# A change to a kernel

A Trainium2 kernel in raw Bass. Each change is traced through the code before it is run; then its result is given, and at the end why.

## The inputs

From the reference program:

~~~python
D_MODEL = 1024
BATCH = 1
SEQ = 256
DEPTH = 1
SSM_EXPAND = 2
D_INNER = SSM_EXPAND * D_MODEL
SSM_HEAD_DIM = 64
SSM_HEADS = D_INNER // SSM_HEAD_DIM
SSM_GROUPS = 4
SSM_STATE = 128
SSM_CONV = 4
SSM_CHUNK = 128
D_CONV = D_INNER + 2 * SSM_GROUPS * SSM_STATE
ATT_HEADS = 16
ATT_HEAD_DIM = 64
ATT_KV_GROUPS = 4
ATT_HPG = ATT_HEADS // ATT_KV_GROUPS
ATT_WIDTH = ATT_HEADS * ATT_HEAD_DIM
KV_WIDTH = ATT_KV_GROUPS * ATT_HEAD_DIM
CMP_BLOCK = 32
CMP_STRIDE = 16
CMP_HIDDEN = 256
SLC_BLOCK = 64
SLC_TOPK = 16
WINDOW = 512
ATT_Q_BLOCK = 64
FORCE_BONUS = 1000.0
N_BRANCH = 2
EPS = 1e-6
NEG_INF = -1e30
IN_SIZES = (D_INNER, D_CONV, SSM_HEADS, ATT_WIDTH, 6 * KV_WIDTH, 3 * ATT_HEADS, ATT_WIDTH, N_BRANCH * D_MODEL)
IN_SPLITS = tuple(int(v) for v in np.cumsum(IN_SIZES)[:-1])
IN_TOTAL = int(sum(IN_SIZES))
kernel_name = 'hybrid_ssd_nsa_griffin_block'
_drawn_inputs = setup_inputs
def setup_inputs(seed: int = 0) -> dict:
    key = jax.random.key(seed)
    ks = jax.random.split(key, 24)
    nl = DEPTH
    def nrm(k, shape, sd):
        return jax.random.normal(k, shape, jnp.float32) * sd
    dt0 = jnp.exp(jax.random.uniform(ks[9], (nl, SSM_HEADS), jnp.float32, math.log(1e-3), math.log(1e-1)))
    fan_cmp = CMP_BLOCK * ATT_HEAD_DIM
    return {
        'x': nrm(ks[0], (BATCH, SEQ, D_MODEL), 1.0),
        'c': nrm(ks[1], (BATCH, D_MODEL), 1.0),
        'w_ada': nrm(ks[2], (nl, D_MODEL, 3 * D_MODEL), 0.5 * D_MODEL ** -0.5),
        'b_ada': nrm(ks[3], (nl, 3 * D_MODEL), 0.01),
        'g_pre': 1.0 + nrm(ks[4], (nl, D_MODEL), 0.05),
        'g_post': 1.0 + nrm(ks[5], (nl, D_MODEL), 0.05),
        'w_in': nrm(ks[6], (nl, D_MODEL, IN_TOTAL), D_MODEL ** -0.5),
        'conv_w': nrm(ks[7], (nl, SSM_CONV, D_CONV), SSM_CONV ** -0.5),
        'conv_b': nrm(ks[8], (nl, D_CONV), 0.01),
        'dt_bias': dt0 + jnp.log(-jnp.expm1(-dt0)),
        'a_log': jnp.log(jax.random.uniform(ks[10], (nl, SSM_HEADS), jnp.float32, 1.0, 16.0)),
        'd_skip': 1.0 + nrm(ks[11], (nl, SSM_HEADS), 0.1),
        'g_ssm_norm': 1.0 + nrm(ks[12], (nl, D_INNER), 0.05),
        'w_ssm_out': nrm(ks[13], (nl, D_INNER, D_MODEL), D_INNER ** -0.5),
        'cmp_pos_k': nrm(ks[14], (nl, CMP_BLOCK, ATT_HEAD_DIM), 0.1),
        'cmp_w1_k': nrm(ks[15], (nl, fan_cmp, CMP_HIDDEN), fan_cmp ** -0.5),
        'cmp_w2_k': nrm(ks[16], (nl, CMP_HIDDEN, ATT_HEAD_DIM), CMP_HIDDEN ** -0.5),
        'cmp_pos_v': nrm(ks[17], (nl, CMP_BLOCK, ATT_HEAD_DIM), 0.1),
        'cmp_w1_v': nrm(ks[18], (nl, fan_cmp, CMP_HIDDEN), fan_cmp ** -0.5),
        'cmp_w2_v': nrm(ks[19], (nl, CMP_HIDDEN, ATT_HEAD_DIM), CMP_HIDDEN ** -0.5),
        'w_nsa_out': nrm(ks[20], (nl, ATT_WIDTH, D_MODEL), ATT_WIDTH ** -0.5),
        'w_out': nrm(ks[21], (nl, D_MODEL, D_MODEL), D_MODEL ** -0.5),
    }
def setup_inputs(seed=0):
    import zlib
    import numpy as np
    out = dict(_drawn_inputs(seed))
    spreads = {}
    factors = {'b_ada': 4.38,
     'conv_b': 8.0,
     'd_skip': 2.923,
     'g_ssm_norm': 2.891,
     'cmp_pos_k': 64.0,
     'cmp_pos_v': 6.157,
     'cmp_w1_k': 5.192,
     'cmp_w2_k': 5.071}
    for name, (base, spread) in spreads.items():
        noise = np.random.default_rng([zlib.crc32(name.encode()), seed]).standard_normal(out[name].shape)
        drawn = base * np.exp(spread * noise) if base else spread * noise
        out[name] = jnp.asarray(drawn.astype(out[name].dtype))
    for name, factor in factors.items():
        out[name] = (out[name] * factor).astype(out[name].dtype)
    return out
~~~

## The kernel

This version passes the check below. Parts that the changes do not touch are left out, as marked.

~~~python
import math
import numpy as np
import concourse.bass as bass
from concourse import mybir
P = 128
SEQ, D_MODEL = 256, 1024
D_INNER, SSM_HEADS, HEAD_DIM, SSM_GROUPS, STATE, CHUNK = 2048, 32, 64, 4, 128, 128
ATT_HEADS, KV_GROUPS, HPG = 16, 4, 4
CMP_BLOCK, CMP_STRIDE, CMP_HIDDEN = 32, 16, 256
N_CMP = (SEQ - CMP_BLOCK) // CMP_STRIDE + 1
EPS = 1e-6
NEG = -1e30
KT = D_MODEL // P
# ... lines 14 to 16 left out
TPG = 4
# ... lines 18 to 29 left out
def weight_units():
    units = [("dtg", 0, 0)]
    units += [("b", j, 0) for j in range(4)] + [("c", j, 0) for j in range(4)]
    for g in range(SSM_GROUPS):
        units += [("x", TPG * g + j, 0) for j in range(TPG)] + [("z", TPG * g + j, 0) for j in range(TPG)]
    units += [("kc", j, 0) for j in range(2)] + [("vc", j, 0) for j in range(2)]
# ... lines 36 to 50 stand in the diff
        after.setdefault(u, []).extend(steps)
    put(2, ("dtT", 0))
    put(6, ("acs", 0))
# ... lines 54 to 56 left out
    for g in range(SSM_GROUPS):
# ... lines 58 to 61 left out
        put(b + 3, ("st", g))
        put(b + 4, ("y", 4 * g), ("y", 4 * g + 1), ("seg", 2 * g + 1))
        put(b + 5, ("ea", 2 * g + 1))
# ... lines 65 to 73 stand in the diff
    put(54, ("hidT", 1))
    put(55, ("kcp", 0))
# ... lines 76 to 114 stand in the diff
    HAPPENS[_s] = _seen.get(_s[0], 0)
    _seen[_s[0]] = HAPPENS[_s] + 1
    if _s[0] in T_STEPS:
        for _n in range(2 if _s[0] == "pt" else 1):
            T_IDX[_s + (_n,)] = len(T_IDX)
    if _s[0] in ("seg", "sc"):
        S_IDX[_s] = len(S_IDX)
    if _s[0] in ("y", "pv"):
        Y_IDX[_s] = len(Y_IDX)
TH_IDX, _pending = {}, None
for _kind, _j, _part in UNITS:
    if _part != LAST_PART.get(_kind, 0):
        continue
    if _kind in CONV or _pending:
# ... lines 129 to 131 left out
    if _kind in CONV:
        _pending = (_kind, _j)
    elif _kind in ("z", "za", "w1k", "w1v"):
        TH_IDX[(_kind, _j)] = len(TH_IDX)
# ... lines 136 to 139 left out
for _name, _n in (("c", KT), ("conv_w", 96), ("conv_b", 24), ("dt_bias", 1), ("g_pre", 8), ("g_post", 8), ("b_ada", 24),
                  ("g_ssm", 16), ("d_skip", 16), ("a_log", SSM_HEADS), ("pos_k", 32), ("pos_v", 32),
                  ("w2k", 256), ("w2v", 128)):
    _par(_name, _n)
CST = {}
# ... lines 145 to 155 stand in the diff
    def place(name, shape, dt, at=None):
        size = (int(np.prod(shape[1:])) * (2 if dt == bf16 else 4) + 63) // 64 * 64
        off = cursor[0] if at is None else at
        if at is None:
            cursor[0] += size
        return nc.alloc_sbuf_tensor_at(name, shape, dt, offset=off)
# ... lines 162 to 164 left out
    RAW = place("w_raw", [P, RAW_SLOTS, 1024], f32)
# ... lines 166 to 168 left out
    CS = place("consts", [P, CST["end"][1]], f32)
    IDB = place("ident_bf16", [P, P], bf16)
    MSL = place("mask_sl_bf16", [P, P], bf16)
    MQK = place("mask_qk_bf16", [P, P], bf16)
# ... lines 173 to 178 stand in the diff
    F0 = place("dt_gate_T", [P, SEQ], f32)
# ... lines 180 to 197 left out
    q_at = cursor[0]
# ... lines 199 to 202 left out
    over_at = cursor[0]
    kb = 1024
    assert over_at + 48 * kb <= 229344, over_at
    ADA = place("w_ada_shift_scale", [P, KT, 2048], f32, at=z_at)
    XT = place("x_T", [P, KT, SEQ], f32, at=over_at)
# ... lines 208 to 243 left out
    ALQ = place("alibi_q", [P, ATT_HEADS * SEQ], bf16, at=over_at + 36 * kb)
    ALK = place("alibi_k", [P, 2, SEQ], bf16, at=over_at + 47 * kb)
# ... lines 246 to 248 left out
    MH = place("merged_hi", [P, 8, SEQ], f32r, at=z_at)
# ... lines 250 to 260 stand in the diff
        return PR[:, a + lo:(b if hi is None else a + hi)]
    def cst(name, lo=0, hi=None):
        a, b = CST[name]
# ... lines 264 to 267 left out
    YB = [nc.alloc_psum_tensor(f"y{i}", [P, 512], f32) for i in range(2)]
    sems = {}
    def sem(name):
        if name not in sems:
            sems[name] = nc.alloc_semaphore(name)
# ... lines 273 to 280 stand in the diff
        for n in ("g_free", "t_full", "t_free", "s_full", "s_free", "y_full", "y_free"))
    consts_made, zeros = sem("consts_made"), sem("zeros")
    cw_ready, sqx_done, ssx_full, varx_done, rx_done, ada_full, rows_done, modT_full, h_f32, h_hi, h_ready = map(
        sem, ("cw_ready", "sqx", "ssx_full", "varx", "rx", "ada_full", "rows", "modT_full", "h_f32", "h_hi_done", "h_ready"))
    abs_done, dt_exp, dt_u, dt_ln, a_exp, gate_tanh, adt_done, hi4_done, cols_ready = map(
        sem, ("abs", "dt_exp", "dt_u", "dt_ln", "a_exp", "gate_tanh", "adt", "hi4", "cols_ready"))
    conv_acc, th_full, gated = map(sem, ("conv_acc_s", "th_full", "gated"))
    xds_done, mv_done, ce_done, ypre_done, ysq_done, rn_done, ynf_done, ynh_done, yn_done = map(
        sem, ("xds", "mv", "ce", "ypre", "ysq", "rn", "ynf", "ynh", "yn"))
    mm_done = [sem("mm0"), sem("mm1")]
# ... lines 291 to 298 stand in the diff
    def conv_src(kind, j):
# ... lines 300 to 302 left out
    def wait_small_full(eng, key):
        eng.wait_ge(t_full[T_IDX[key] % 2], T_IDX[key] // 2 + 1)
    def wait_small_out(eng, key):
        eng.wait_ge(t_free[T_IDX[key] % 2], T_IDX[key] // 2 + 1)
# ... lines 307 to 322 left out
    def wait_y_full(eng, key):
        eng.wait_ge(y_full[Y_IDX[key] % 2], Y_IDX[key] // 2 + 1)
    def wait_y_out(eng, key):
        eng.wait_ge(y_free[Y_IDX[key] % 2], Y_IDX[key] // 2 + 1)
    def finished_tile(u):
        kind, j, part = UNITS[u]
        return (kind, j) if part == LAST_PART.get(kind, 0) else None
    def compress_blocks(eng, e, b):
# ... lines 331 to 333 left out
        for g in range(KV_GROUPS):
            rows = slice(64 * (g % 2), 64 * (g % 2) + 64)
            kv = KVC[rows, 2 * b + g // 2, :].rearrange("p (j r n) -> p n r j", r=8, n=2)
            for n in range(2):
                for half in range(2):
                    r = PR[rows, pos + 16 * half + n:pos + 16 * half + 16:2].unsqueeze(2).to_broadcast([64, 8, N_CMP])
                    e.tensor_tensor(BLK[64 * n:64 * n + 64, b, 8 * half:8 * half + 8, N_CMP * g:N_CMP * (g + 1)],
                                    kv[:, n, :, half:half + N_CMP], r, ALU.add).then_inc(blk_done[b], 1)
                    if b:
                        eng.wait_ge(blk_done[b], 4 * g + 2 * n + half + 1)
# ... lines 344 to 356 stand in the diff
                        sp.wait_ge(lo_ready, SPLIT_IDX[v] + 1)
# ... lines 358 to 372 stand in the diff
                sp.dma_start(out[:, m, :], OUT[:, m, :]).then_inc(out_done, 16)
            sp.wait_ge(out_done, 8 * 16)
        @block.tensor
        def _(pe):
            ident = cst("ident")
            pe.wait_ge(cst_in_s, 16)
            pe.wait_ge(sqx_done, 1)
            for k in range(KT):
                last = nc.tensor.matmul(YB[0][:, 0:SEQ], cst("ones"), SQX[:, k, :], start=(k == 0), stop=(k == KT - 1))
            last.then_inc(ssx_full, 1)
            pe.wait_ge(par_in_s, 16)
# ... lines 384 to 390 left out
            pe.wait_ge(zeros, 1)
# ... lines 392 to 398 stand in the diff
                    pe.wait_ge(t_free[n % 2], n // 2)
                return TB[n % 2]
            def end_small(ins, key):
                ins.then_inc(t_full[T_IDX[key] % 2], 1)
# ... lines 403 to 408 stand in the diff
                    wait_tile_out(pe, tiles[tile - 2])
                raw = RAW[:, u % RAW_SLOTS, :]
                if kind in NATIVE:
                    b = 0 if kind == "w1k" else 1
                    pe.wait_ge(w_in[u % RAW_SLOTS], 16 * (u // RAW_SLOTS + 1))
# ... lines 414 to 419 left out
                    last.then_inc(native_mm, 1)
                    return
                n = SPLIT_IDX[u]
                if kind == "ssm":
                    hi, lo, k0, parts = YNH, YNL, 8 * part, 2
                    if j == 0:
# ... lines 426 to 433 stand in the diff
                    hi, lo, k0, parts = HH, HL, 0, 1
# ... lines 435 to 440 stand in the diff
                    w_lo = WL[:, n % LO_SLOTS, P * k:P * k + P]
                    first, end = (k == 0 and part == 0), (k == KT - 1 and part == parts - 1)
# ... lines 443 to 446 left out
            for step in STEPS:
# ... lines 448 to 450 left out
                elif what == "dtT":
# ... lines 452 to 454 left out
                    for c in range(2):
                        last = nc.tensor.transpose(bank[:, P * c:P * c + P], F0[:, P * c:P * c + P], ident)
                    end_small(last, key)
                elif what == "acs":
# ... lines 459 to 464 stand in the diff
                    last = nc.tensor.matmul(bank[:, 256:256 + SSM_HEADS], cst("tri_strict"), ADT4[:, 0, 0, :],
                                            start=True, stop=True)
                    end_small(last, key)
                elif what == "bt":
                    key = step + (0,)
                    bank = begin_small(key)
                    pe.wait_ge(gated, TH_IDX[("b", 3)] + 1)
# ... lines 472 to 547 left out
                        last = nc.tensor.matmul(bank[:, 0:SEQ], cst("ones"), SQ[:, t, :], start=(t == 0), stop=(t == TPG - 1))
# ... lines 549 to 637 left out
                elif what == "pv":
                    n = Y_IDX[step]
                    bank = YB[n % 2]
                    if n >= 2:
# ... lines 642 to 647 stand in the diff
                        wait_small_out(pe, ("pt", h, 0))
                        wait_small_out(pe, ("pt", h, 1))
                    nc.tensor.matmul(bank[:, 0:SEQ], VC[:, g, i % 2, :], PCT[:, g, :], start=True, stop=False,
                                     skip_group_check=True)
                    for b in range(2):
                        for kt in range(2):
                            for k in range(2):
                                src = PT[:, k, b, 0:SEQ] if kt == 0 else PT[:, k, b, SEQ:SEQ + P]
# ... lines 656 to 675 stand in the diff
                elif what == "osq":
                    if i == 0:
                        wait_y_out(pe, ("pv", 6))
                        wait_y_out(pe, ("pv", 7))
                    wait_tile_out(pe, ("out", i))
                    last = nc.tensor.matmul(YB[0][:, 0:SEQ], cst("ones"), SQO[:, i % 2, :], start=(i == 0), stop=(i == 7))
                    last.then_inc(osq_full, 1)
        @block.scalar
        def _(act):
            def split_hi(n):
                u = SPLIT_UNITS[n]
                act.wait_ge(w_in[u % RAW_SLOTS], 16 * (u // RAW_SLOTS + 1))
                if n >= HI_SLOTS:
                    act.wait_ge(unit_mm, n - HI_SLOTS + 1)
                nc.scalar.copy(WH[:, n % HI_SLOTS, :], RAW[:, u % RAW_SLOTS, :]).then_inc(hi_ready, 1)
# ... lines 691 to 696 left out
            def read_out(tile):
# ... lines 698 to 743 left out
                elif kind == "nsa":
                    act.wait_ge(mf_done, j + 1)
                    nc.scalar.copy(MH[:, j, :], MTMP[:, j % 2, 1, :]).then_inc(mh_done, 1)
                elif kind == "out":
                    nc.scalar.copy(OUT[:, j, :], bank)
                    if j >= 2:
                        act.wait_ge(osq_full, j - 1)
                    nc.scalar.activation(SQO[:, j % 2, :], bank, ACT.Square).then_inc(g_free[t % 2], 1)
            act.wait_ge(x_in, 16)
            nc.scalar.activation(SQX[:], XT[:], ACT.Square).then_inc(sqx_done, 1)
            act.wait_ge(par_in_s, 16)
# ... lines 755 to 760 stand in the diff
                nc.scalar.copy(ROWS[32 * j:32 * j + 1, :], SB[0][32 * j:32 * j + 1, :]).then_inc(rows_done, 1)
# ... lines 762 to 779 stand in the diff
                    read_out(done)
                elif what == "dtT":
                    wait_small_full(act, key)
                    nc.scalar.copy(DTT[:], bank[:, 0:2 * P].rearrange("p (c f) -> p c f", c=2)).then_inc(release, 1)
# ... lines 784 to 813 left out
                elif what == "ea":
# ... lines 815 to 817 left out
                    nc.scalar.activation(EA[:].rearrange("p j l -> p (j l)"), bank[:, :], ACT.Exp).then_inc(release, 1)
                elif what == "ysq":
                    act.wait_ge(ypre_done, TPG * (i + 1))
                    if i >= 1:
                        wait_small_full(act, ("ssq", i - 1, 0))
                    nc.scalar.activation(SQ[:], Z[:, TPG * i:TPG * (i + 1), :], ACT.Square).then_inc(ysq_done, 1)
# ... lines 824 to 830 stand in the diff
                    wait_small_full(act, key)
                    if i == 0:
                        nc.scalar.mul(HIDK[:].rearrange("p k n -> p (k n)"), bank[:, 0:120], 0.5).then_inc(release, 1)
                    else:
                        act.wait_ge(zeros, 2)
# ... lines 836 to 838 left out
                        last.then_inc(release, 1)
# ... lines 840 to 843 left out
                elif what == "vcp":
                    wait_small_full(act, key)
                    act.wait_ge(zeros, 3)
                    for hh in range(4):
                        rows = slice(32 * hh, 32 * hh + 32)
                        last = nc.scalar.copy(VC[rows, :, hh // 2, 64 * (hh % 2):64 * (hh % 2) + 64],
                                              bank[rows, 0:256].rearrange("p (g d) -> p g d", g=KV_GROUPS))
                    last.then_inc(release, 1)
                elif what == "vt":
                    wait_small_full(act, key)
                    nc.scalar.copy(V[:, i, :, :, :].rearrange("p k g d -> p (k g d)"), bank[:, :]).then_inc(release, 1)
                elif what == "cs":
                    act.wait_ge(cs_sub, 1)
                    nc.scalar.activation(CSW[:], CSW[:], ACT.Exp).then_inc(cs_exp, 1)
# ... lines 858 to 865 stand in the diff
                        act.wait_ge(max_done, 2 * i + qt + 1)
# ... lines 867 to 872 left out
                elif what == "pt":
                    wait_small_full(act, key)
                    if i >= 2:
                        wait_y_full(act, ("pv", i // 2 - 1))
                    nc.scalar.copy(PT[:, i % 2, :, 0:SEQ], bank[:, :].rearrange("p (b q) -> p b q", b=2)).then_inc(release, 1)
# ... lines 878 to 889 stand in the diff
        def _(dve):
            count = [0]
            def link(ins):
                count[0] += 1
                ins.then_inc(dve_seq, 1)
                dve.wait_ge(dve_seq, count[0])
            def split_lo(n):
                u = SPLIT_UNITS[n]
                dve.wait_ge(hi_ready, n + 1)
                if n >= LO_SLOTS:
                    dve.wait_ge(unit_mm, n - LO_SLOTS + 1)
                nc.vector.tensor_tensor(WL[:, n % LO_SLOTS, :], RAW[:, u % RAW_SLOTS, :], WH[:, n % HI_SLOTS, :],
                                        ALU.subtract).then_inc(lo_ready, 1)
# ... lines 903 to 909 left out
            def read_out(tile):
# ... lines 911 to 915 left out
                if kind in CONV:
                    ci, col = conv_index(kind, j), conv_src(kind, j)
                    dve.wait_ge(conv_acc, ci + 1)
                    for tap in (2, 1, 0):
                        s = 3 - tap
                        ins = nc.vector.scalar_tensor_tensor(ACC[:, ci % 2, s:SEQ], GB[t % 2][:, 0:SEQ - s],
# ... lines 922 to 939 left out
                    gate(tile, HID[0:60, int(kind == "w1v"), :], GB[t % 2][0:60, 0:CMP_HIDDEN], 60)
                elif kind in ("ks", "kw"):
                    br = int(kind == "kw")
                    for half in range(2):
                        for dup in range(2):
                            dve.wait_ge(kh_done, 8 * br + 4 * j + 4)
                            rows = slice(64 * dup, 64 * dup + 64)
# ... lines 947 to 958 left out
                elif kind == "nsa":
# ... lines 960 to 965 left out
                    nc.vector.tensor_tensor(MTMP[:, j % 2, 1, :], MTMP[:, j % 2, 0, :], YS[:, j, :], ALU.add).then_inc(mf_done, 1)
                    for m in ([j - 1] if j else []) + ([7] if j == 7 else []):
                        dve.wait_ge(mh_done, m + 1)
                        nc.vector.tensor_tensor(ML[:, m, :], MTMP[:, m % 2, 1, :], MH[:, m, :], ALU.subtract).then_inc(ml_done, 1)
            dve.wait_ge(par_in_s, 16)
            nc.vector.tensor_scalar(CW[:], PR[:, PAR["conv_w"][0]:PAR["conv_b"][1]], 0.5, None, ALU.mult).then_inc(cw_ready, 1)
            dve.wait_ge(ssx_full, 1)
            nc.vector.tensor_scalar(RX[:, 0, :], YB[0][:, 0:SEQ], 1.0 / D_MODEL, EPS, ALU.mult, ALU.add).then_inc(varx_done, 1)
# ... lines 974 to 979 stand in the diff
                                         par("b_ada", 0, 16).rearrange("p (j m) -> p j m", j=4), ALU.add))
            link(nc.vector.scalar_tensor_tensor(AB[:, 0:8], MOD[:, 8:16], 1.0, par("g_pre"), ALU.add, ALU.mult))
            for k in range(KT):
                nc.vector.tensor_scalar(XT[:, k, :], XT[:, k, :], AB[:, k:k + 1], MOD[:, k:k + 1], ALU.mult,
                                        ALU.add).then_inc(h_f32, 1)
                if k >= 1:
                    dve.wait_ge(h_hi, k)
# ... lines 987 to 1003 stand in the diff
                    read_out(done)
                elif what == "dtT":
# ... lines 1006 to 1010 left out
                    nc.vector.tensor_scalar(DTW[:, 3], DTW[:, 2], 1.0, None, ALU.add).then_inc(dt_u, 1)
# ... lines 1012 to 1025 left out
                elif what == "acs":
                    dve.wait_ge(hi4_done, 1)
                    dve.wait_ge(consts_made, 7)
                    acs = bank[:, 0:2 * P].rearrange("p (c l) -> p c l", c=2)
# ... lines 1030 to 1064 left out
                elif what == "yn":
# ... lines 1066 to 1071 left out
                    nc.vector.scalar_tensor_tensor(YT[:, i % 2, :], Z[:, i, :], par("g_ssm", i, i + 1), RN[:, 1, :], ALU.mult,
                                                   ALU.mult).then_inc(ynf_done, 1)
                elif what == "ynlo":
                    dve.wait_ge(ynh_done, i + 1)
                    nc.vector.tensor_tensor(YNL[:, i, :], YT[:, i % 2, :], YNH[:, i, :], ALU.subtract).then_inc(yn_done, 1)
                elif what == "blk" and i == 0:
                    compress_blocks(dve, nc.vector, 0)
                elif what == "kcp":
                    dve.wait_ge(kch_done, 1)
                    nc.vector.tensor_tensor(KCL[:, :, 0:N_CMP], bank[:, 0:60].rearrange("p (g j) -> p g j", g=KV_GROUPS),
# ... lines 1082 to 1087 stand in the diff
                    wait_small_out(dve, key)
                    link(nc.vector.tensor_reduce(CSM[:, 0], CSW[:], AX.X, ALU.max))
                    nc.vector.tensor_tensor(CSW[:], CSW[:], CSM[:, 0].unsqueeze(3).to_broadcast([P, 2, ATT_HEADS, 16]),
                                            ALU.subtract).then_inc(cs_sub, 1)
                elif what == "cs2":
                    dve.wait_ge(cs_exp, 1)
                    dve.wait_ge(zeros, 6)
# ... lines 1095 to 1119 left out
                elif what == "pt":
# ... lines 1121 to 1124 left out
                    if i < 2:
                        wait_small_full(dve, ("ct", 1, 0))
# ... lines 1127 to 1129 left out
                elif what == "pv":
                    n = Y_IDX[step]
                    wait_y_full(dve, step)
                    dve.wait_ge(gated, TH_IDX[("za", i)] + 1)
                    nc.vector.tensor_tensor(ZA[:, i, :], ZA[:, i, :], YB[n % 2][:, 0:SEQ], ALU.mult).then_inc(y_free[n % 2], 1)
# ... lines 1135 to 1141 stand in the diff
                                                 par("b_ada", 16, 24).rearrange("p (j m) -> p j m", j=4), ALU.add))
                    link(nc.vector.tensor_tensor(GG[:, 1, :], GG[:, 0, :], par("g_post"), ALU.mult))
            dve.wait_ge(osq_full, 8)
            nc.vector.tensor_scalar(RF[:, 0, :], YB[0][:, 0:SEQ], 1.0 / D_MODEL, 4.0 * EPS, ALU.mult, ALU.add).then_inc(varf_done, 1)
            dve.wait_ge(rf_done, 1)
            link(nc.vector.reciprocal(RF[:, 1, :], RF[:, 0, :]))
            dve.wait_ge(xr_in, 16)
# ... lines 1149 to 1159 left out
        def _(pool):
            made = [0]
            def link(ins):
                made[0] += 1
                ins.then_inc(pool_seq, 1)
                pool.wait_ge(pool_seq, made[0])
            nc.gpsimd.memset(ROWS[:], 0.0).then_inc(zeros, 1)
            pool.wait_ge(zeros, 1)
            for n, (ap, value) in enumerate(((ST[0:64].bitcast(f32), 1.0), (TP[64:128], -1.0), (ONZ[0:64].bitcast(f32), 1.0),
                                             (ONZ[64:128].bitcast(f32), 0.0))):
# ... lines 1170 to 1175 stand in the diff
            def moving_rows(quad):
# ... lines 1177 to 1180 left out
            for step in STEPS:
# ... lines 1182 to 1210 left out
                elif what == "blk" and i == 0:
                    nc.gpsimd.memset(HVR[:], 0.0).then_inc(zeros, 1)
                elif what == "blk":
                    compress_blocks(pool, nc.gpsimd, 1)
# ... lines 1215 to 1226 stand in the diff
    onehot = (i[:, None] % SSM_HEADS == np.arange(SSM_HEADS)[None, :]).astype(f)
    slopes = (2.0 ** (-8.0 * np.arange(1, ATT_HEADS + 1) / ATT_HEADS)).astype(f)
    t = np.arange(SEQ).reshape(2, P).T
    end = np.arange(16) * CMP_STRIDE + CMP_BLOCK - 1
# ... lines 1231 to 1237 left out
    consts = np.concatenate([np.asarray(parts[n], f).reshape(P, -1) for n in CST if n != "end"], axis=1)
# ... lines 1239 to 1245 left out
    alibi_q = np.zeros((P, ATT_HEADS, SEQ), np.uint16)
    alibi_k = np.zeros((P, 2, SEQ), np.uint16)
    pos = np.arange(SEQ, dtype=f)
    for n, bits in enumerate(bf16_bits(np.repeat(slopes[:, None], SEQ, 1).copy())):
        alibi_q[n] = bits
        alibi_k[n] = (pos.view(np.uint32) >> 16).astype(np.uint16)[None, :]
# ... lines 1252 to 1258 stand in the diff
    def cols(v, n):
        return v.reshape(n, P).T
# ... lines 1261 to 1263 left out
    w_in = w["w_in"][0]
# ... lines 1265 to 1270 left out
    dtg[:, GATE_ROW:GATE_ROW + 48] = w_in[:, OFF_GATE:OFF_GATE + 48]
    tiles["dtg"] = tile_of(dtg)
    ssm = tile_of(w["w_ssm_out"][0])
# ... lines 1274 to 1283 stand in the diff
            wpack[u] = tiles[kind][j].reshape(P, 1024)
    dt_bias = np.zeros((P, 1), f)
# ... lines 1286 to 1288 left out
    parts = {"c": cols(w["c"][0], KT), "conv_w": w["conv_w"][0].reshape(4, 24, P).transpose(2, 1, 0).reshape(P, 96),
             "conv_b": cols(w["conv_b"][0], 24), "dt_bias": dt_bias, "g_pre": cols(w["g_pre"][0], 8),
             "g_post": cols(w["g_post"][0], 8), "b_ada": cols(w["b_ada"][0], 24), "g_ssm": cols(w["g_ssm_norm"][0], 16),
             "d_skip": cols(np.repeat(w["d_skip"][0], HEAD_DIM), 16), "a_log": np.repeat(w["a_log"], P, 0),
             "pos_k": pos["cmp_pos_k"], "pos_v": pos["cmp_pos_v"],
# ... lines 1294 to 1303 stand in the diff
    nc = bacc.Bacc("TRN2", target_bir_lowering=False, num_devices=1)
    arrays, args = {}, []
    for name, a in lay_out(inputs).items():
        a = np.ascontiguousarray(a)
        arrays[f"in_{name}"] = a
        args.append(nc.dram_tensor(f"in_{name}", a.shape, mybir.dt.from_np(a.dtype), kind="ExternalInput").ap())
# ... lines 1310 to 1314 left out
~~~

## The check

Each version is built for the chip and then run in the instruction-level simulator with its race detector on. The run must end, and the outputs must be finite and agree with the reference within bounds. A version can fail by a data race, a semaphore race, a deadlock, NaN or inf, wrong values, a read of memory that it has not written, or a refusal by the build. The simulator fills memory that was never written with NaN and refuses most reads of bytes that still belong to an earlier tile.

## Change 1, to the kernel above

~~~diff
--- before.py
+++ after.py
@@ -36,15 +36,17 @@
     units += [("w1k", 0, part) for part in range(4)] + [("w1v", 0, part) for part in range(4)]
     for kind in ("ks", "vs", "kw", "vw"):
         units += [(kind, j, 0) for j in range(2)]
-    units += [("q", j, 0) for j in range(8)] + [("za", j, 0) for j in range(8)]
+    for j in range(8):
+        units += [("q", j, 0), ("ag", 0, j)]
+    units += [("za", j, 0) for j in range(8)]
     units += [("mg", j, 0) for j in range(16)]
     units += [("ssm", j, part) for j in range(8) for part in range(2)]
     units += [("nsa", j, 0) for j in range(8)] + [("out", j, 0) for j in range(8)]
     return units
 UNITS = weight_units()
-NATIVE = ("w1k", "w1v")
+NATIVE = ("w1k", "w1v", "ag")
 CONV = ("b", "c", "x")
-LAST_PART = {"w1k": 3, "w1v": 3, "ssm": 1}
+LAST_PART = {"w1k": 3, "w1v": 3, "ssm": 1, "ag": 8}
 def schedule():
     after = {}
     def put(u, *steps):
@@ -65,9 +67,10 @@
         put(b + 7, ("y", 4 * g + 2), ("y", 4 * g + 3))
         put(b + 8, ("ysq", g))
         put(b + 9, ("ssq", g))
-        for j in range(TPG):
-            put(b + 11 + j, ("yn", TPG * g + j))
-            put(b + 12 + j, ("ynlo", TPG * g + j))
+        for j in range(TPG + 2):
+            for ahead, name in ((2, "ynlo"), (1, "ynhi"), (0, "yn")):
+                if 0 <= j - ahead < TPG:
+                    put(b + 11 + j, (name, TPG * g + j - ahead))
     put(43, ("blk", 0))
     put(45, ("blk", 1))
     put(51, ("hidT", 0))
@@ -76,39 +79,45 @@
     put(56, ("vcp", 0))
     put(58, ("vt", 0))
     put(62, ("vt", 1))
-    put(70, ("cs", 0))
-    put(72, ("cs2", 0))
-    put(75, ("ct", 0))
-    put(76, ("ct", 1))
+    za = UNITS.index(("za", 0, 0))
+    put(za, ("agR", 0))
+    put(za + 1, ("agT", 0))
+    put(za + 1, ("cs", 0))
+    put(za + 3, ("cs2", 0))
+    put(za + 5, ("ct", 0))
+    put(za + 6, ("ct", 1))
     for h in range(ATT_HEADS):
-        put(73 + 2 * h, ("sc", h))
-        put(74 + 2 * h, ("ps", h))
-        put(76 + 2 * h, ("pt", h))
+        put(za + 2 + 2 * h, ("sc", h))
+        put(za + 3 + 2 * h, ("ex", h))
+        put(za + 4 + 2 * h, ("ps", h))
+        put(za + 6 + 2 * h, ("pt", h))
     for p in range(ATT_HEADS // 2):
-        put(79 + 4 * p, ("pv", p))
-        put(max(95, 80 + 4 * p) + (0 if p < 7 else 0), ("osp", p))
-    put(112, ("adag", 0))
-    put(113, ("adagT", 0))
-    for m in range(8):
-        put(118 + m if m < 7 else 124, ("osq", m) if m < 7 else ("none", 0))
+        put(za + 10 + 4 * p, ("pv", p))
+        put(max(za + 26, za + 11 + 4 * p), ("osp", p))
+    out0 = UNITS.index(("out", 0, 0))
+    for m in range(7):
+        put(out0 + 1 + m, ("osq", m))
     steps = []
     for u in range(len(UNITS)):
         steps.append(("gemm", u))
         steps += after.get(u, [])
-    steps.append(("flush", 0))
-    steps.append(("osq", 7))
-    return [s for s in steps if s[0] != "none"]
-STEPS = schedule()
+    steps += [("flush", 0), ("osq", 7)]
+    late = []
+    for u in range(len(UNITS)):
+        late += [("gemm", u)] + after.get(u - 1, [])
+    late += [("flush", 0)] + after.get(len(UNITS) - 1, [])
+    return steps, late
+STEPS, LATE_STEPS = schedule()
 SPLIT_IDX, NATIVE_IDX, TILE_IDX = {}, {}, {}
 for _u, (_kind, _j, _part) in enumerate(UNITS):
     if _kind in NATIVE:
         NATIVE_IDX[_u] = len(NATIVE_IDX)
     else:
         SPLIT_IDX[_u] = len(SPLIT_IDX)
-    if _part == 0:
+    if _part == 0 and _kind != "ag":
         TILE_IDX[(_kind, _j)] = len(TILE_IDX)
 SPLIT_UNITS = sorted(SPLIT_IDX)
-T_STEPS = ("dtT", "acs", "bt", "cb", "xt", "ea", "st", "ssq", "hidT", "kcp", "vcp", "vt", "cs", "ct", "pt", "adag", "adagT")
+T_STEPS = ("dtT", "acs", "bt", "cb", "xt", "ea", "st", "ssq", "hidT", "kcp", "vcp", "vt", "cs", "ct", "pt", "agT")
 T_IDX, S_IDX, Y_IDX, HAPPENS = {}, {}, {}, {}
 _seen = {}
 for _s in STEPS:
@@ -145,11 +154,12 @@
 def _cst(name, n):
     CST[name] = (CST["end"][1] if "end" in CST else 0, (CST["end"][1] if "end" in CST else 0) + n)
     CST["end"] = (0, CST[name][1])
-for _name, _n in (("ident", P), ("tri", P), ("tri_strict", P), ("ones", P), ("mask_sl", P), ("mask_qk", P),
+for _name, _n in (("ident", P), ("ones", P), ("tri", P), ("tri_strict", P), ("mask_sl", P), ("mask_qk", P),
                   ("onehot", SSM_HEADS), ("bias_c", 2 * 16 * 16), ("valid_c", 2 * 16)):
     _cst(_name, _n)
-RAW_SLOTS, HI_SLOTS, LO_SLOTS = 6, 3, 3
-def build(nc, xT, par_in, cst_in, alibi_q, alibi_k, w_ada1, w_ada2, wpack, out):
+RAW_SLOTS, HI_SLOTS, LO_SLOTS = 4, 4, 4
+AHEAD = LO_SLOTS - 1
+def build(nc, xT, par_in, cst_in, alibi_q, alibi_k, w_ada1, wpack, out):
     f32, f32r, bf16 = mybir.dt.float32, mybir.dt.float32r, mybir.dt.bfloat16
     ALU, ACT, AX = mybir.AluOpType, mybir.ActivationFunctionType, mybir.AxisListType
     cursor = [(nc.sbuf_base + 63) // 64 * 64]
@@ -173,6 +183,7 @@
     CW = place("conv_half", [P, 120], f32)
     MOD = place("mod", [P, 16], f32)
     AB = place("ada_scale", [P, 16], f32)
+    GG = place("gate_times_g", [P, 2, 8], f32)
     GATE = place("att_gate", [P, 2, ATT_HEADS, 3], f32)
     SM = place("softmax_small", [P, 2, 4, 4], f32)
     ys_at = cursor[0]
@@ -250,11 +261,9 @@
     ML = place("merged_lo", [P, 8, SEQ], f32r, at=z_at + 8 * kb)
     MTMP = place("merge_tmp", [P, 2, 2, SEQ], f32, at=over_at + 16 * kb)
     SQO = place("out_sq", [P, 2, SEQ], f32, at=over_at + 20 * kb)
-    ROWS2 = place("ada_gate_rows", [P, 256], f32, at=over_at + 22 * kb)
-    GG = place("gate_times_g", [P, 2, 8], f32, at=over_at + 23 * kb)
+    ROWS2 = place("ada_gate_rows", [P, 256], f32, at=over_at + 4 * kb)
     RF = place("rstd_out", [P, 2, SEQ], f32, at=over_at + 24 * kb)
     XR = place("x_residual", [P, 8, SEQ], f32, at=over_at + 28 * kb)
-    ADA2 = place("w_ada_gate", [P, KT, 1024], f32, at=q_at)
     OUT = place("out_T", [P, 8, SEQ], f32, at=q_at - 8 * kb)
     def par(name, lo=0, hi=None):
         a, b = PAR[name]
@@ -273,8 +282,8 @@
         return sems[name]
     ada_in = [sem(f"ada_in{k}") for k in range(KT)]
     w_in = [sem(f"w_in{r}") for r in range(RAW_SLOTS)]
-    par_in_s, cst_in_s, x_in, al_in, al2_in, ada2_in, xr_in, out_done = map(
-        sem, ("params_in", "consts_in", "x_in", "alibi_in", "alibi2_in", "ada2_in", "xr_in", "out_done"))
+    par_in_s, cst_in_s, cst2_in_s, x_in, al_in, al2_in, xr_in, out_done = map(
+        sem, ("params_in", "consts_in", "consts2_in", "x_in", "alibi_in", "alibi2_in", "xr_in", "out_done"))
     hi_ready, lo_ready, unit_mm, native_mm = map(sem, ("hi_ready", "lo_ready", "unit_mm", "native_mm"))
     g_free, t_full, t_free, s_full, s_free, y_full, y_free = (
         [sem(f"{n}{b}") for b in range(2)]
@@ -291,8 +300,8 @@
     blk_done = [sem("blk0"), sem("blk1")]
     kch_done, kh_done, qh_done, cs_sub, cs_exp, pc_done, max_done, p_done, oh_done, o_split = map(
         sem, ("kch", "kh", "qh", "cs_sub", "cs_exp", "pc", "max", "p", "oh", "o_split"))
-    mf_done, mh_done, ml_done, osq_full, varf_done, rf_done, fin_done = map(
-        sem, ("mf", "mh", "ml", "osq_full", "varf", "rf", "fin"))
+    rows2_done, mf_done, mh_done, ml_done, osq_full, varf_done, rf_done, fin_done = map(
+        sem, ("rows2", "mf", "mh", "ml", "osq_full", "varf", "rf", "fin"))
     dve_seq, act_seq, pool_seq = sem("dve_seq"), sem("act_seq"), sem("pool_seq")
     def conv_index(kind, j):
         return {"b": j, "c": 4 + j, "x": 8 + j}[kind]
@@ -344,13 +353,18 @@
     with nc.Block() as block:
         @block.sync
         def _(sp):
+            early = 2 * P
             sp.dma_start(PR[:], par_in).then_inc(par_in_s, 16)
-            sp.dma_start(XT[:], xT).then_inc(x_in, 16)
+            sp.dma_start(CS[:, 0:early], cst_in[:, 0:early]).then_inc(cst_in_s, 16)
             for k in range(KT):
                 sp.dma_start(ADA[:, k, :], w_ada1[:, k, :]).then_inc(ada_in[k], 16)
                 if k == 1:
-                    sp.dma_start(CS[:], cst_in).then_inc(cst_in_s, 16)
-            for u in range(len(UNITS)):
+                    sp.dma_start(XT[:], xT).then_inc(x_in, 16)
+                if k == KT - 2:
+                    sp.dma_start(RAW[:, 0, :], wpack[0]).then_inc(w_in[0], 16)
+            sp.dma_start(RAW[:, 1, :], wpack[1]).then_inc(w_in[1], 16)
+            sp.dma_start(CS[:, early:CST["end"][1]], cst_in[:, early:CST["end"][1]]).then_inc(cst2_in_s, 16)
+            for u in range(2, len(UNITS)):
                 if u >= RAW_SLOTS:
                     v = u - RAW_SLOTS
                     if v in SPLIT_IDX:
@@ -358,15 +372,13 @@
                     else:
                         sp.wait_ge(native_mm, NATIVE_IDX[v] + 1)
                 sp.dma_start(RAW[:, u % RAW_SLOTS, :], wpack[u]).then_inc(w_in[u % RAW_SLOTS], 16)
-                if u == 66:
+                if u == UNITS.index(("q", 0, 0)):
                     wait_small_full(sp, ("vcp", 0, 0))
-                    sp.wait_ge(gated, TH_IDX[("x", 15)] + 1)
-                    sp.dma_start(ALQ[:].bitcast(mybir.dt.uint16), alibi_q).then_inc(al_in, 16)
-                    sp.dma_start(ALK[:].bitcast(mybir.dt.uint16), alibi_k).then_inc(al2_in, 16)
-                if u == 110:
-                    sp.wait_ge(s_full[1], len(S_IDX))
+                    sp.wait_ge(zeros, 8)
+                    sp.dma_start(ALQ[0:6].bitcast(mybir.dt.uint16), alibi_q).then_inc(al_in, 16)
+                    sp.dma_start(ALK[0:6].bitcast(mybir.dt.uint16), alibi_k).then_inc(al2_in, 16)
+                if u == UNITS.index(("out", 0, 0)):
                     wait_y_out(sp, ("pv", 7))
-                    sp.dma_start(ADA2[:], w_ada2).then_inc(ada2_in, 16)
                     sp.dma_start(XR[:], xT).then_inc(xr_in, 16)
             for m in range(8):
                 sp.wait_ge(fin_done, m + 1)
@@ -392,7 +404,6 @@
             for m in range(4):
                 last = nc.tensor.transpose(SB[1][:, P * m:P * m + P], ROWS[:, P * m:P * m + P], ident)
             last.then_inc(modT_full, 1)
-            pe.wait_ge(h_ready, KT)
             def begin_small(key):
                 n = T_IDX[key]
                 if n >= 2:
@@ -403,6 +414,15 @@
             tiles = list(TILE_IDX)
             def weight_unit(u):
                 kind, j, part = UNITS[u]
+                if kind == "ag":
+                    if part == 0:
+                        wait_y_out(pe, ("y", 15))
+                    pe.wait_ge(w_in[u % RAW_SLOTS], 16 * (u // RAW_SLOTS + 1))
+                    for q in range(4):
+                        last = nc.tensor.matmul(YB[1][32 * q:32 * q + 1, 0:256], par("c", part, part + 1),
+                                                RAW[:, u % RAW_SLOTS, 256 * q:256 * q + 256], start=(part == 0), stop=(part == KT - 1))
+                    last.then_inc(native_mm, 1)
+                    return
                 tile = TILE_IDX[(kind, j)]
                 bank = GB[tile % 2]
                 if part == 0 and tile >= 2:
@@ -426,8 +446,6 @@
                         pe.wait_ge(yn_done, 8 * (part + 1))
                 elif kind == "nsa":
                     hi, lo, k0, parts = OH, OL, 0, 1
-                    if j == 0:
-                        pe.wait_ge(o_split, 8)
                 elif kind == "out":
                     hi, lo, k0, parts = MH, ML, 0, 1
                 else:
@@ -435,6 +453,10 @@
                 pe.wait_ge(hi_ready, n + 1)
                 pe.wait_ge(lo_ready, n + 1)
                 for k in range(KT):
+                    if u == 0:
+                        pe.wait_ge(h_ready, k + 1)
+                    if kind == "nsa" and j == 0:
+                        pe.wait_ge(o_split, k + 1)
                     if kind == "out" and j == 0:
                         pe.wait_ge(ml_done, k + 1)
                     w_hi = WH[:, n % HI_SLOTS, P * k:P * k + P]
@@ -459,6 +481,7 @@
                     key = step + (0,)
                     bank = begin_small(key)
                     pe.wait_ge(adt_done, 1)
+                    pe.wait_ge(cst2_in_s, 16)
                     for c in range(2):
                         nc.tensor.matmul(bank[:, P * c:P * c + P], ADT4[:, c, :, :].rearrange("p r h -> p (r h)"),
                                          cst("tri"), start=True, stop=True)
@@ -642,6 +665,7 @@
                         pe.wait_ge(y_free[n % 2], n // 2)
                     g = (2 * i) // HPG
                     if i == 0:
+                        pe.wait_ge(rows2_done, 4)
                         wait_small_out(pe, ("ct", 0, 0))
                         wait_small_out(pe, ("ct", 1, 0))
                     for h in (2 * i, 2 * i + 1):
@@ -656,20 +680,10 @@
                                 last = nc.tensor.matmul(bank[64 * k:64 * k + 64, P * kt:SEQ], V[:, b, kt, g, :], src,
                                                         start=False, stop=(b == 1 and kt == 1), skip_group_check=True)
                     last.then_inc(y_full[n % 2], 1)
-                elif what == "adag":
-                    key = step + (0,)
-                    bank = begin_small(key)
-                    pe.wait_ge(ada2_in, 16)
-                    for k in range(KT):
-                        for j in range(4):
-                            last = nc.tensor.matmul(bank[32 * j:32 * j + 1, 0:256], par("c", k, k + 1),
-                                                    ADA2[:, k, 256 * j:256 * j + 256], start=(k == 0), stop=(k == KT - 1))
-                    end_small(last, key)
-                elif what == "adagT":
-                    key = step + (0,)
-                    bank = begin_small(key)
-                    wait_small_out(pe, ("adag", 0, 0))
-                    pe.wait_ge(zeros, 7)
+                elif what == "agT":
+                    key = step + (0,)
+                    bank = begin_small(key)
+                    pe.wait_ge(rows2_done, 4)
                     for m in range(2):
                         last = nc.tensor.transpose(bank[:, P * m:P * m + P], ROWS2[:, P * m:P * m + P], ident)
                     end_small(last, key)
@@ -755,6 +769,7 @@
             nc.scalar.activation(AEX[:], par("a_log"), ACT.Exp).then_inc(a_exp, 1)
             act.wait_ge(varx_done, 1)
             nc.scalar.activation(RX[:, 0, :], RX[:, 0, :], ACT.Sqrt).then_inc(rx_done, 1)
+            split_hi(0)
             act.wait_ge(zeros, 1)
             act.wait_ge(ada_full, 1)
             for j in range(4):
@@ -762,18 +777,18 @@
             for k in range(KT):
                 act.wait_ge(h_f32, k + 1)
                 nc.scalar.copy(HH[:, k, :], XT[:, k, :]).then_inc(h_hi, 1)
-            for n in range(2):
+            for n in range(1, AHEAD):
                 split_hi(n)
             act.wait_ge(cw_ready, 1)
             done = None
-            for step in STEPS:
+            for step in LATE_STEPS:
                 what, i = step
                 key = step + (0,)
                 bank = TB[T_IDX[key] % 2] if key in T_IDX else None
                 release = t_free[T_IDX[key] % 2] if key in T_IDX else None
                 if what == "gemm":
-                    if i + 2 in SPLIT_IDX:
-                        split_hi(SPLIT_IDX[i + 2])
+                    if i + AHEAD in SPLIT_IDX:
+                        split_hi(SPLIT_IDX[i + AHEAD])
                     read_out(done)
                     done = finished_tile(i)
                 elif what == "flush":
@@ -824,7 +839,7 @@
                 elif what == "ssq":
                     wait_small_out(act, key)
                     nc.scalar.activation(RN[:, 0, :], RN[:, 0, :], ACT.Sqrt).then_inc(rn_done, 1)
-                elif what == "yn":
+                elif what == "ynhi":
                     act.wait_ge(ynf_done, i + 1)
                     nc.scalar.copy(YNH[:, i, :], YT[:, i % 2, :]).then_inc(ynh_done, 1)
                 elif what == "hidT":
@@ -858,8 +873,8 @@
                 elif what == "ct":
                     wait_small_full(act, key)
                     nc.scalar.copy(PCT[:, 2 * i:2 * i + 2, :].rearrange("p g q -> p (g q)"), bank[:, :]).then_inc(release, 1)
-                elif what == "sc":
-                    n, k = S_IDX[step], i % 2
+                elif what == "ex":
+                    n, k = S_IDX[("sc", i)], i % 2
                     if i >= 2:
                         wait_small_full(act, ("pt", i - 2, 1))
                     for qt in range(2):
@@ -878,12 +893,11 @@
                 elif what == "osp":
                     wait_y_out(act, ("pv", i))
                     nc.scalar.copy(OH[:, i, :], ZA[:, i, :]).then_inc(oh_done, 1)
-                elif what == "adag":
-                    wait_small_full(act, key)
+                elif what == "agR":
                     act.wait_ge(zeros, 7)
+                    act.wait_ge(native_mm, NATIVE_IDX[UNITS.index(("ag", 0, KT - 1))] + 1)
                     for j in range(4):
-                        last = nc.scalar.copy(ROWS2[32 * j:32 * j + 1, :], bank[32 * j:32 * j + 1, 0:256])
-                    last.then_inc(release, 1)
+                        nc.scalar.copy(ROWS2[32 * j:32 * j + 1, :], YB[1][32 * j:32 * j + 1, 0:256]).then_inc(rows2_done, 1)
             act.wait_ge(varf_done, 1)
             nc.scalar.activation(RF[:, 0, :], RF[:, 0, :], ACT.Sqrt).then_inc(rf_done, 1)
         @block.vector
@@ -974,6 +988,7 @@
             dve.wait_ge(rx_done, 1)
             link(nc.vector.reciprocal(RX[:, 1, :], RX[:, 0, :]))
             link(nc.vector.tensor_tensor(XT[:], XT[:], RX[:, 1, :].unsqueeze(1).to_broadcast([P, KT, SEQ]), ALU.mult))
+            split_lo(0)
             dve.wait_ge(modT_full, 1)
             rows = SB[1][:, :].rearrange("p (m j r) -> p j m r", m=4, j=4)[:, :, :, 0]
             link(nc.vector.tensor_tensor(MOD[:].rearrange("p (j m) -> p j m", j=4), rows,
@@ -987,17 +1002,17 @@
                     nc.vector.tensor_tensor(HL[:, k - 1, :], XT[:, k - 1, :], HH[:, k - 1, :], ALU.subtract).then_inc(h_ready, 1)
             dve.wait_ge(h_hi, KT)
             nc.vector.tensor_tensor(HL[:, KT - 1, :], XT[:, KT - 1, :], HH[:, KT - 1, :], ALU.subtract).then_inc(h_ready, 1)
-            for n in range(2):
+            for n in range(1, AHEAD):
                 split_lo(n)
             done = None
-            for step in STEPS:
+            for step in LATE_STEPS:
                 what, i = step
                 key = step + (0,)
                 bank = TB[T_IDX[key] % 2] if key in T_IDX else None
                 release = t_free[T_IDX[key] % 2] if key in T_IDX else None
                 if what == "gemm":
-                    if i + 2 in SPLIT_IDX:
-                        split_lo(SPLIT_IDX[i + 2])
+                    if i + AHEAD in SPLIT_IDX:
+                        split_lo(SPLIT_IDX[i + AHEAD])
                     read_out(done)
                     done = finished_tile(i)
                 elif what == "flush":
@@ -1082,6 +1097,7 @@
                                             KCH[:, :, 0:N_CMP], ALU.subtract).then_inc(release, 1)
                 elif what == "cs":
                     wait_small_full(dve, key)
+                    dve.wait_ge(cst2_in_s, 16)
                     sc = bank[:, :].rearrange("p (t h j) -> p t h j", t=2, h=ATT_HEADS)
                     nc.vector.tensor_tensor(CSW[:], sc, cst("bias_c").rearrange("p (t h j) -> p t h j", t=2, h=ATT_HEADS),
                                             ALU.add).then_inc(release, 1)
@@ -1135,7 +1151,7 @@
                 elif what == "osp":
                     dve.wait_ge(oh_done, i + 1)
                     nc.vector.tensor_tensor(OL[:, i, :], ZA[:, i, :], OH[:, i, :], ALU.subtract).then_inc(o_split, 1)
-                elif what == "adagT":
+                elif what == "agT":
                     wait_small_full(dve, key)
                     rows = bank[:, 0:2 * P].rearrange("p (m j r) -> p j m r", m=2, j=4)[:, :, :, 0]
                     link(nc.vector.tensor_tensor(GG[:, 0, :].rearrange("p (j m) -> p j m", j=4), rows,
@@ -1170,6 +1186,7 @@
                 nc.gpsimd.memset(ap, value).then_inc(consts_made, 1)
                 pool.wait_ge(consts_made, n + 1)
             pool.wait_ge(cst_in_s, 16)
+            pool.wait_ge(cst2_in_s, 16)
             nc.gpsimd.tensor_copy(IDB[:], cst("ident")).then_inc(consts_made, 1)
             nc.gpsimd.tensor_copy(MSL[:], cst("mask_sl")).then_inc(consts_made, 1)
             nc.gpsimd.tensor_copy(MQK[:], cst("mask_qk")).then_inc(consts_made, 1)
@@ -1215,12 +1232,16 @@
                     nc.gpsimd.memset(VC[:], 0.0).then_inc(zeros, 1)
                     nc.gpsimd.memset(KCH[:].bitcast(f32), 0.0).then_inc(zeros, 1)
                     nc.gpsimd.memset(KCL[:].bitcast(f32), 0.0).then_inc(zeros, 1)
-                elif what == "cs":
-                    pool.wait_ge(ynf_done, 16)
+                elif what == "vt" and i == 0:
+                    wait_small_full(pool, ("vcp", 0, 0))
+                    wait_y_full(pool, ("y", 15))
+                    wait_y_full(pool, ("y", 14))
+                    pool.wait_ge(yn_done, 16)
                     nc.gpsimd.memset(PC[:], 0.0).then_inc(zeros, 1)
-                elif what == "osp" and i == 7:
-                    wait_y_full(pool, ("pv", 7))
                     nc.gpsimd.memset(ROWS2[:], 0.0).then_inc(zeros, 1)
+                    pool.wait_ge(gated, TH_IDX[("w1v", 0)] + 1)
+                    nc.gpsimd.memset(ALK[:], 0.0)
+                    nc.gpsimd.memset(ALQ[:], 0.0).then_inc(zeros, 1)
 def host_constants():
     f = np.float32
     i = np.arange(P)
@@ -1252,7 +1273,7 @@
     for n, bits in enumerate(bf16_bits((-slopes[:, None] * pos[None, :]).astype(f))):
         alibi_q[3 + n] = bits
         alibi_k[3 + n] = np.uint16(0x3F80)
-    return consts, alibi_q.reshape(P, -1), alibi_k
+    return consts, alibi_q.reshape(P, -1)[0:6], alibi_k[0:6]
 def lay_out(inputs):
     w = {k: np.asarray(v) for k, v in inputs.items()}
     f = np.float32
@@ -1274,10 +1295,13 @@
     tiles["nsa"], tiles["out"] = tile_of(w["w_nsa_out"][0]), tile_of(w["w_out"][0])
     w1 = {k: w[n][0].reshape(16, 2, 64, CMP_HIDDEN).transpose(1, 2, 0, 3).reshape(P, 4, 1024)
           for k, n in (("w1k", "cmp_w1_k"), ("w1v", "cmp_w1_v"))}
+    ada = w["w_ada"][0].reshape(KT, P, 3 * D_MODEL).transpose(1, 0, 2)
     wpack = np.empty((len(UNITS), P, 1024), f)
     for u, (kind, j, part) in enumerate(UNITS):
         if kind in w1:
             wpack[u] = w1[kind][:, part]
+        elif kind == "ag":
+            wpack[u] = ada[:, part, 2048:3072]
         elif kind == "ssm":
             wpack[u] = ssm[j][:, 8 * part:8 * part + 8].reshape(P, 1024)
         else:
@@ -1294,10 +1318,9 @@
              "w2k": np.concatenate([w2["cmp_w2_k"]] * 2, 2).reshape(P, 256), "w2v": w2["cmp_w2_v"].reshape(P, 128)}
     params = np.concatenate([parts[n] for n in PAR if n != "end"], axis=1)
     xT = w["x"][0].T.reshape(KT, P, SEQ).transpose(1, 0, 2)
-    ada = w["w_ada"][0].reshape(KT, P, 3 * D_MODEL).transpose(1, 0, 2)
     consts, alibi_q, alibi_k = host_constants()
     return {"xT": xT, "params": params, "consts": consts, "alibi_q": alibi_q, "alibi_k": alibi_k,
-            "w_ada1": ada[:, :, 0:2048], "w_ada2": ada[:, :, 2048:3072], "wpack": wpack}
+            "w_ada1": ada[:, :, 0:2048], "wpack": wpack}
 def kernel(**inputs):
     import concourse.bacc as bacc
     from concourse.bass_utils import run_bass_kernel_spmd
~~~

### Trace

1. The hunks, in order.
   - Units: `ag` (8 native units) is interleaved with `q`, and `LAST_PART["ag"]` is 8.
   - Schedule: `yn`/`ynhi`/`ynlo` are separate steps; `agR`, `agT`, `cs`, `ct`, `sc`, `ex`, `ps`, `pt` and `pv` are placed relative to `za`; `LATE_STEPS` is added; `agT` replaces `adag` and `adagT` in `T_STEPS`.
   - Constants and slots: `ones` moves next to `ident`; RAW/HI/LO slots are 4/4/4 and `AHEAD` is 3.
   - Memory: `GG` gets its own place, `ROWS2` moves to `over_at + 4 * kb`, `ADA2` goes.
   - Semaphores: `cst2_in_s` and `rows2_done` are new.
   - SP: early loads of RAW 0 and 1, a split constants load, and ALQ/ALK rows 0 to 5 after `zeros` 8.
   - PE: `ag` accumulates in `YB[1]`; per-k waits on `h_ready` and `o_split`; `agT` uses a TB bank.
   - ACT: early `split_hi(0)`, late order, `ynhi`, `ex`, `agR`. DVE: early `split_lo(0)`, late order, `agT`.
   - Pool: memsets of PC, ROWS2, ALK and ALQ at `vt` 0. Host: packing.

2. Unit indices. `dtg` is 0, `b` and `c` are 1 to 8, the groups are 9 to 40, `kc`/`vc` 41 to 44, `w1k`/`w1v` 45 to 52, and `ks` to `vw` 53 to 60. Then `q` j is 61+2j, `ag` j is 62+2j (last 76), and `za` 0 is 77. `ag` parts run 0 to 7, so `LAST_PART` 8 makes `finished_tile` return None and the TH loop skip them. It has no `TILE_IDX` entry and needs none, because `weight_unit` returns before the lookup.

3. Can the four-slot pipeline lock? RAW slot u%4 is reloaded after `lo_ready` or `native_mm` of u-4. In an all-split stretch, ACT at gemm i runs `split_hi(i+3)` and waits `unit_mm >= i`, that is, PE has finished gemm i-1. At i=0 this is n=3 with no slot wait; n=0 is early and n=1, 2 come from `range(1, AHEAD)`. At i=40 it is n=43 waiting for 40. Of the splits, PE needs only split i to finish gemm i, and that was made three gemms earlier. At i=59 the target is unit 62, native, and is skipped. PE waits directly on `w_in[2]` at 16*16 for it, and one load per slot is in flight. No cycle arises here.

4. Can `LATE_STEPS` lock? ACT and DVE handle after(u) following gemm u+1's read-out, which needs only PE gemm u. PE issues after(u) before gemm u+1 and may wait on ACT's after(u). ACT reaches it with `unit_mm >= u+1`, already given by gemm u. This closes for PE, ACT and DVE. Pool's remaining step bodies are left out.

5. `yn` chain: group order is `ynlo` j-2, `ynhi` j-1, `yn` j. `YT[i % 2]` is rewritten by `yn` i+2 on DVE after `ynlo` i, which waited `ynh_done >= i + 1`, so ACT's read is over too. The last `ynlo` sits at unit 41+16=57, before Pool's `yn_done` 16 at unit 58.

6. `YB[1]` for `ag`: part 0 waits until `("y", 15)` is read out. Four M=1 outputs land at partitions 0, 32, 64 and 96; each is in its own quadrant, and the Trainium skill's PSUM page states that accumulation groups in different quadrants of one bank are independent. `agR` waits for the eighth `ag` through `native_mm`, and makes four increments of `rows2_done`. `pv` 0 waits `rows2_done` 4 before `pv` 1 (Y index 17) touches `YB[1]`.

7. Pool zeros: ROWS is 1, HVR 2, VC 3, KCH 4, KCL 5, PC 6, ROWS2 7, ALQ 8. ALK has no increment but precedes ALQ on the same queue over the same 128 partitions; each core finishes its share of ALK before that of ALQ, so SP's `zeros` 8 covers both. The old waits on `vcp` and `gated` are kept, since `w1v` follows `x` 15 in TH order. What else lives near `over_at + 4 * kb` is left out.

8. `agT` as a small step. It sits at unit za+1=78, ahead of `cs` in the same unit, with `ct` 0 at 82. Call its index in `T_IDX` k; `cs` is k+1 and `ct` 0 is k+2, because `sc`, `ex`, `ps` and `agR` are not in `T_STEPS` and the first `pt` is at 83. PE's `begin_small` is `if n >= 2: pe.wait_ge(t_free[n % 2], n // 2)`. Does anyone release bank k%2 after `agT`?
   The reader on DVE is `wait_small_full(dve, key)`, then `rows = bank[...]`, then `link(...GG[:, 0, :]...)` and `link(...GG[:, 1, :]...)`. `link` increments only `dve_seq`. The next line is `dve.wait_ge(osq_full, 8)` outside the loop. No `.then_inc(release, 1)` appears, and line numbering leaves no hidden line in that branch: 1135 to 1141 in the hunk, 1142 and 1143 printed, then the `osq_full` wait.

9. Does another engine supply it? ACT's removed `adag` branch had `last.then_inc(release, 1)`, for the `adag` bank only; the new `agR` branch increments `rows2_done` only, and ACT shows no `agT` branch. Pool cannot read PSUM. In the earlier order `adagT` was at unit 113, after the last `pt` at 76+30=106, so no later small step needed its bank. Now `ct` 0, `ct` 1 and 32 `pt` banks follow.

10. Count by hand. Before `agT`, same-parity steps have released `k // 2` times, exactly what `agT`'s own wait demands. `ct` 0 at k+2 needs `(k + 2) // 2 = k // 2 + 1`. For illustration, with k=40 it waits `t_free[0] >= 21` while the count stays 20. `cs` at k+1 releases the other parity. The next same-parity release is `ct` 0's own copy on ACT, which waits `t_full` from PE. PE therefore stops at `ct` 0, ACT stops at its `ct` wait, DVE soon lacks units, and SP waits on RAW slots.

11. Remaining places. `cst2_in_s` is waited by `acs`, `cs` and Pool; `ident` and `ones` are in the first 2*128 columns. `XT` still has its `x_in` wait. `GG` is written by `agT` with nothing else at its place. `ex` keeps the `max_done` and `pt` waits.

12. Weighing. The missing release of the `agT` bank is met on every schedule, at the first same-parity small step, `ct` 0. The possible overlap at `over_at + 4 * kb` rests on left-out lines and has no printed evidence. The forecast is a hang with PE waiting on `t_free` that nothing can raise.

Verdict before the run: it deadlocks (chance of passing: 5 in 100).

### Result

The version deadlocked.

~~~text
DeadlockException: Deadlock detected!
simulate(): machine quiescent with 14 timeline(s) still parked — deadlock:
  Core 0: ACT waits for PE, PE waits for ACT.
  Core 0: ACT is stuck at I-5397 (TensorCopy, kernel.py:875): t_full1 (Sem127) is 18 and must be >= 19. PE I-2915 (Matmult, kernel.py:629) would add 1, but comes 4 instructions after I-2911, where PE is stuck; 16 more instructions would add to it.
  Core 0: PE is stuck at I-2911 (EventSemaphore, just before kernel.py:629): t_free1 (Sem129) is 17 and must be >= 18. ACT I-5397 (TensorCopy, kernel.py:875) would add 1, but ACT is stuck at it; 16 more instructions would add to it.
  Core 0: PL is stuck at I-7405 (EventSemaphore, just after kernel.py:1244): barrier_Pool_Activation_PE_DVE_SP_gather (Sem96) is 0 and must be >= 4. ACT I-7396 (Drain, just after kernel.py:902) would add 1, but comes 263 instructions after I-5397, where ACT is stuck; 3 more instructions would add to it.
  Core 0: DVE is stuck at I-6704 (EventSemaphore, just before kernel.py:915): hi_ready (Sem120) is 71 and must be >= 72. ACT I-5406 (TensorCopy, kernel.py:704) would add 1, but comes 6 instructions aft
~~~

## Trying a fix

Steps 8 to 10 found it: at `ct` 0, PE wants `t_free1` 18 and finds 17, while ACT wants `t_full1` 19 and finds 18. The eighteenth fill is `agT`'s, index 35. Its missing release belongs on the DVE add, the only PSUM reader in that branch.

~~~diff
--- before.py
+++ after.py
@@ -1155,6 +1155,7 @@
                     wait_small_full(dve, key)
                     rows = bank[:, 0:2 * P].rearrange("p (m j r) -> p j m r", m=2, j=4)[:, :, :, 0]
-                    link(nc.vector.tensor_tensor(GG[:, 0, :].rearrange("p (j m) -> p j m", j=4), rows,
-                                                 par("b_ada", 16, 24).rearrange("p (j m) -> p j m", j=4), ALU.add))
+                    nc.vector.tensor_tensor(GG[:, 0, :].rearrange("p (j m) -> p j m", j=4), rows,
+                                            par("b_ada", 16, 24).rearrange("p (j m) -> p j m", j=4), ALU.add).then_inc(release, 1)
+                    wait_small_out(dve, key)
                     link(nc.vector.tensor_tensor(GG[:, 1, :], GG[:, 0, :], par("g_post"), ALU.mult))
             dve.wait_ge(osq_full, 8)
~~~

The add raises `t_free1` from 17 to 18 once it has read the bank, so `ct` 0 may start. `wait_small_out` waits for that same 18 before the multiply reads `GG[:, 0, :]`, as the `cs` branch does, and `link` counts itself, so dropping one shifts nothing. No space changes. What remains is a fault past `ct` that the stop hid, such as a memory overlap in left-out lines; passing is likelier. Chance of passing: 79 in 100.

The patched version passed the check.

The run confirms the missing release: with `.then_inc(release, 1)` on the add, the patched version passed, though it was not run on a chip. The patch cures the fault. `wait_small_out(dve, key)` keeps the order that the replaced `link` gave, so no overlap and no part of the change is given up. The run showed no memory fault past `ct`.

## Why change 1 failed

The rule comes from `begin_small`: a step on a TB bank waits for a count of releases, so a step must release its bank whenever a later small step uses that bank.

The starting kernel's `adagT` released nothing either. It was the last small step, so no step waited for its bank.

A chip would hang too: the Trainium skill's page on debugging hangs lists unsatisfiable semaphore waits as a cause.

The trace in hindsight. The forecast of a hang was right, and by the right cause: steps 8, 9 and 10 decide the case, and they hold.

The illustration "k=40" in step 10 stands for the real 35, on the odd bank. The ACT and DVE stalls forecast there appear in the message. Its "SP waits on RAW slots" does not appear in the printed part.

Step 5's unit 57 assumes a group base of 41, which rests on left-out lines. Step 7's claim that what lives near `over_at + 4 * kb` is left out, and step 12's that an overlap there has no printed evidence, are false: `XT` is placed at `over_at` and takes 8 KiB per partition, so `ROWS2` lies on the bytes of `XT[:, 4, :]`. That overlap is safe, because Pool waits for `yn_done` 16 before it clears `ROWS2`, and the printed accesses to `XT` are over by then. Other neighbours rest on left-out lines. The patched version keeps that placement, `LATE_STEPS` and the four slots and passes, so the check found no fault in them.

To carry over. When a step that uses a rotating PSUM bank moves from the end of a schedule to the middle, check that its last reader raises the free semaphore that the next step on that bank counts, because as the last user it could omit this unnoticed.
